# A change to a kernel

A Trainium2 kernel in raw Bass. Each change is traced through the code before it is run; then its result is given, and at the end why.

## The inputs

From the reference program:

~~~python
D_MODEL = 1024
BATCH = 1
SEQ = 1024
DEPTH = 1
DEC_BATCH = 8
DEC_SEQ = 16
PAST_LEN = 128
CHUNK = 64
Q_BLOCK = 128
HEAD_DIM = 64
SB_HEADS = 8
FOX_HEADS = 8
SB_WIDTH = SB_HEADS * HEAD_DIM
FOX_WIDTH = FOX_HEADS * HEAD_DIM
IN_WIDTH = 3 * SB_WIDTH + 3 * FOX_WIDTH + FOX_HEADS
N_GROUPS = 4
EXPERTS_PER_GROUP = 4
N_EXPERTS = N_GROUPS * EXPERTS_PER_GROUP
TOP_K = 2
EXPERT_HIDDEN = 256
N_MOD = 6
RMS_EPS = 1e-6
kernel_name = 'stickbreak_fox_hmoe_stream_step'
_drawn_inputs = setup_inputs
def setup_inputs(seed: int = 0) -> dict:
    key = jax.random.key(seed)
    ks = jax.random.split(key, 32)
    f32 = jnp.float32
    def nrm(k, shape, scale):
        return jax.random.normal(k, shape, f32) * scale
    d = D_MODEL
    return {
        'x_prompt': nrm(ks[0], (BATCH, SEQ, d), 1.0),
        'x_sample': nrm(ks[1], (DEC_BATCH, DEC_SEQ, d), 1.0),
        'cache_sb_k': nrm(ks[2], (DEPTH, DEC_BATCH, SB_HEADS, PAST_LEN, HEAD_DIM), 1.0),
        'cache_sb_v': nrm(ks[3], (DEPTH, DEC_BATCH, SB_HEADS, PAST_LEN, HEAD_DIM), 1.0),
        'cache_fox_k': nrm(ks[4], (DEPTH, DEC_BATCH, FOX_HEADS, PAST_LEN, HEAD_DIM), 1.0),
        'cache_fox_v': nrm(ks[5], (DEPTH, DEC_BATCH, FOX_HEADS, PAST_LEN, HEAD_DIM), 1.0),
        'cache_fox_logf': jax.nn.log_sigmoid(2.0 + nrm(ks[6], (DEPTH, DEC_BATCH, FOX_HEADS, PAST_LEN), 1.0)),
        'c_prompt': nrm(ks[7], (BATCH, d), 1.0),
        'c_sample': nrm(ks[8], (DEC_BATCH, d), 1.0),
        'w_ada': nrm(ks[9], (DEPTH, d, N_MOD * d), d ** -0.5),
        'b_ada': nrm(ks[10], (DEPTH, N_MOD * d), 0.01),
        'g_mix': 1.0 + nrm(ks[11], (DEPTH, d), 0.02),
        'w_in': nrm(ks[12], (DEPTH, d, IN_WIDTH), d ** -0.5),
        'b_f': 2.0 + nrm(ks[13], (DEPTH, FOX_HEADS), 0.1),
        'w_ba': nrm(ks[14], (DEPTH, SB_WIDTH, d), SB_WIDTH ** -0.5),
        'w_bb': nrm(ks[15], (DEPTH, FOX_WIDTH, d), FOX_WIDTH ** -0.5),
        'w_gate': nrm(ks[16], (DEPTH, d, 2 * d), d ** -0.5),
        'b_gate': nrm(ks[17], (DEPTH, 2 * d), 0.01),
        'w_out': nrm(ks[18], (DEPTH, d, d), d ** -0.5),
        'g_moe': 1.0 + nrm(ks[19], (DEPTH, d), 0.02),
        'w_rg': nrm(ks[20], (DEPTH, d, N_GROUPS), d ** -0.5),
        'b_rg': nrm(ks[21], (DEPTH, N_GROUPS), 0.01),
        'w_re': nrm(ks[22], (DEPTH, d, N_EXPERTS), d ** -0.5),
        'b_re': nrm(ks[23], (DEPTH, N_EXPERTS), 0.01),
        'w1': nrm(ks[24], (DEPTH, N_EXPERTS, d, EXPERT_HIDDEN), d ** -0.5),
        'w3': nrm(ks[25], (DEPTH, N_EXPERTS, d, EXPERT_HIDDEN), d ** -0.5),
        'w2': nrm(ks[26], (DEPTH, N_EXPERTS, EXPERT_HIDDEN, d), EXPERT_HIDDEN ** -0.5),
        'g_final': 1.0 + nrm(ks[27], (d,), 0.02),
    }
def setup_inputs(seed=0):
    import zlib
    import numpy as np
    out = dict(_drawn_inputs(seed))
    spreads = {}
    factors = {'b_gate': 22.662,
     'b_rg': 55.438,
     'b_re': 60.634,
     'g_final': 30.141,
     'g_mix': 2.779,
     'cache_fox_logf': 2.843,
     'g_moe': 3.749}
    for name, (base, spread) in spreads.items():
        noise = np.random.default_rng([zlib.crc32(name.encode()), seed]).standard_normal(out[name].shape)
        drawn = base * np.exp(spread * noise) if base else spread * noise
        out[name] = __import__('jax').numpy.asarray(drawn.astype(out[name].dtype))
    for name, factor in factors.items():
        out[name] = (out[name] * factor).astype(out[name].dtype)
    return out
~~~

## The kernel

This version passes the check below. Parts that the changes do not touch are left out, as marked.

~~~python
import concourse.bass as bass
from concourse import mybir
from contextlib import ExitStack
F32 = mybir.dt.float32
F32R = mybir.dt.float32r
BF16 = mybir.dt.bfloat16
I32 = mybir.dt.int32
ACT = mybir.ActivationFunctionType
ALU = mybir.AluOpType
AX = mybir.AxisListType.X
P = 128
D = 1024
KD = D // P
# ... lines 14 to 16 left out
TT = T // P
# ... lines 18 to 24 left out
NG, EG, NE, EH = 4, 4, 16, 256
# ... lines 26 to 28 left out
LO = 32
EPS = 1e-6
class Count:
    def __init__(self, sem, base=0):
        self.sem, self.base, self.n = sem, base, 0
# ... lines 34 to 41 left out
def program(nc, x_prompt, x_sample, cache_sb_k, cache_sb_v, cache_fox_k, cache_fox_v, cache_fox_logf,
# ... lines 43 to 61 left out
        def sem(name):
            taken.append(nc.alloc_semaphore(f"{stage}_{name}"))
            return taken[-1]
        if stage != "all":
            ctx.callback(give_back)
        sb = lambda name, shape, dt=F32: ctx.enter_context(nc.sbuf_tensor(f"{stage}_{name}", shape, dt))
        return sb, sem
    with top:
        sb, sem = holder(top, "all")
        ident = sb("ident", [P, P])
# ... lines 72 to 77 left out
        TB = top.enter_context(nc.psum_tensor("TB", [P, 2, 512], F32))
        def stage_pre(hhi, hlo, both, wvhi, wvlo, z):
            ctx = ExitStack()
            with ctx:
# ... lines 82 to 84 left out
                W = LO + NR
# ... lines 86 to 92 left out
                fw = sb("fw", [P, KD, LO + H], F32R)
# ... lines 94 to 163 left out
                def _(pool):
                    step = Count(consts)
                    step.inc(pool.memset(ident[:], 0.0))
                    step.then_wait(pool, pool.memset(eps[:], EPS))
                    step.then_wait(pool, pool.affine_select(out=ident[:], in_=ident[:], compare_op=ALU.not_equal, fill=1.0, base=0,
                                                            pattern=[[-1, P]], channel_multiplier=1))
                    step.inc(pool.tensor_copy(identb[:], ident[:]))
# ... lines 171 to 173 left out
                def _(pe):
                    pe.wait_ge(consts, CONSTS)
                    pe.wait_ge(c_ready, 1)
                    for k in range(KD):
                        m = pe.transpose(G[:, 4, k * 16:k * 16 + NR], csig[:, k * P:(k + 1) * P], ident[0:NR, 0:NR])
                    m.then_inc(c_turned, 1)
                    pe.wait_ge(small_in, 48)
                    pe.transpose(G[:, 5, 0:NV], vrow[:, :], ident[0:NV, 0:NV]).then_inc(vec_turned, 1)
                    def products(c):
# ... lines 183 to 189 left out
                        for kk in range(2):
                            k = 2 * (c % 4) + kk
                            for q, w in enumerate((whi, wlo)):
                                m = pe.matmul(TB[0:W, n % 2, :], both[:, k, :], w[c % len(w)][:, kk, :], start=k == 0 and q == 0, stop=k == KD - 1 and q == 1)
                        m.then_inc(chunk_done, 1)
                    def turn_ada(n):
                        pe.wait_ge(ada_row, n + 1)
                        for j in range(4):
                            m = pe.transpose(TB[:, n % 2, j * 64:j * 64 + W], ada[n % 2][:, j * P:(j + 1) * P], ident[0:W, 0:W])
                        m.then_inc(ada_turned, 1)
                    def turn_x(t):
# ... lines 201 to 203 left out
                        for k in range(KD):
                            m = pe.transpose(G[:, 2 * (t % 2) + k // 4, (k % 4) * P:(k % 4 + 1) * P], xrow[t % NX][:, k * P:(k + 1) * P], ident[:])
                        m.then_inc(turned, 1)
                    def part(k):
                        pe.wait_ge(hi_ready, k + 1)
                        pe.wait_ge(lo_ready, k + 1)
                        for q, a in enumerate((hhi, hlo)):
                            for c in range(NC):
                                m = pe.matmul(G[0:LO + H, 3 + c, 0:CH], fw[:, k, :], a[:, k, c * CH:(c + 1) * CH],
# ... lines 213 to 240 left out
                def _(act):
# ... lines 242 to 248 left out
                    def take_x(t):
                        if not on_dve(t):
                            act.wait_ge(turned, t + 1)
                            act.activation(xT[:, :, t * P:(t + 1) * P], banks(t), ACT.Copy).then_inc(x_act, 1)
                    def high_v(c):
                        act.wait_ge(raw_in[at_v[c] % 4], 16 * (at_v[c] // 4 + 1))
                        act.activation(wvhi[:, 2 * c:2 * c + 2, :], raw[at_v[c] % 4][:], ACT.Copy).then_inc(v_hi, 1)
                    def high_w(c):
# ... lines 257 to 259 left out
                        act.activation(whi[c % NW][:], raw[at_w[c] % 4][:], ACT.Copy).then_inc(w_hi, 1)
                    def take_ada(n):
# ... lines 262 to 264 left out
                        act.activation(ada[n % 2][:], TB[0:W, n % 2, :], ACT.Copy).then_inc(ada_row, 1)
# ... lines 266 to 268 left out
                    def high(k):
                        act.wait_ge(done_dve if k % 2 else done_act, k // 2 + 1)
                        act.wait_ge(late_ready, k // 4 + 1)
                        act.activation(hhi[:, k, :], xT[:, k, :], ACT.Copy).then_inc(hi_ready, 1)
# ... lines 273 to 275 left out
                    act.activation(both[:, :, 0:NR], c_cols, ACT.Copy).then_inc(both_hi, 1)
# ... lines 277 to 290 left out
                    act.activation(fw[:, :, 0:H], fraw[:], ACT.Copy).then_inc(f_hi, 1)
# ... lines 292 to 311 left out
                def _(dve):
# ... lines 313 to 315 left out
                    def finish(n):
                        half, r = GROUPS[n]
                        dve.wait_ge(ada_turned, n + 1)
                        src = TB[:, n % 2, 0:4 * 64].rearrange("p (k n) -> p k n", n=64)
# ... lines 320 to 323 left out
                        if r == 0:
                            dve.tensor_tensor(a, src[:, :, LO:W], a, ALU.add).then_inc(ada_ready, 1)
                        else:
                            step.then_wait(dve, dve.tensor_tensor(a, src[:, :, LO:W], a, ALU.add))
# ... lines 328 to 358 left out
                    for t in range(TT):
                        scale(t)
                        if t == 0:
                            dve.wait_ge(both_hi, 1)
                            dve.tensor_copy(cT, c_cols)
                            dve.tensor_tensor(both[:, :, LO:W], c_cols, both[:, :, 0:NR].bitcast(F32), ALU.subtract).then_inc(both_lo, 1)
# ... lines 365 to 379 left out
                    dve.tensor_tensor(fw[:, :, LO:LO + H], fraw[:], fw[:, :, 0:H].bitcast(F32), ALU.subtract).then_inc(f_lo, 1)
# ... lines 381 to 400 left out
                    dve.tensor_tensor(tokens(z[:]), G[LO:LO + H, 3:6, 0:CH], tokens(z[:]), ALU.add)
        def stage_project(hhi, hlo, both, wvhi, wvlo, z, first_q, first_in, last_gate, last_out):
            ctx = ExitStack()
            with ctx:
# ... lines 405 to 490 left out
                def turned_k(m, part):
                    return (TB[:, 0, :], TB[:, 1, :], TB[:, 0, 0:P])[part]
# ... lines 493 to 622 left out
                def _(pe):
                    def turn_k(u, part):
# ... lines 625 to 632 left out
                        for b in range(4 * part, min(4 * part + 4, TT)):
                            x = pe.transpose(turned_k(m, part)[:, (b % 4) * P:(b % 4 + 1) * P], src[:, b * P:(b + 1) * P], ident[:])
                        x.then_inc(k_turned, 1)
                    def turn_cache(c):
# ... lines 637 to 641 left out
                        for b in range(NB):
                            x = pe.transpose(TB[:, b // 4, (b % 4) * P:(b % 4 + 1) * P], cache[c % 2][:, b, :], ident[:])
                        x.then_inc(c_turned, 1)
                    for u in range(1, NU):
# ... lines 646 to 653 left out
                        for k in range(KD):
# ... lines 655 to 660 left out
                            elif kind[0] == "a":
                                for q, w in enumerate((wvhi, wvlo)):
                                    m = pe.matmul(G[0:LO + NR, g, :], both[:, k, :], w[:, k, :], start=k == 0 and q == 0, stop=k == KD - 1 and q == 1)
# ... lines 664 to 679 left out
                def _(act):
                    def high(c):
# ... lines 682 to 688 left out
                        act.activation(hi, src, ACT.Copy).then_inc(w_hi, 1)
                    for u in range(NU):
# ... lines 691 to 703 left out
                        if kind[0] == "v":
# ... lines 705 to 707 left out
                            act.activation(tok[n % 2][:].rearrange("p (c n) -> p c n", n=512), banks(u), ACT.Copy).then_inc(ev_act, 1)
                        elif kind[0] == "q":
# ... lines 710 to 712 left out
                            act.activation(three(qrow[n % 2]), src, ACT.Copy, scale=scale_of(kind)).then_inc(ev_act, 1)
                        elif kind[0] == "k":
# ... lines 715 to 720 left out
                            act.activation(three(full[m % 2]), src, ACT.Copy).then_inc(ev_act, 1)
# ... lines 722 to 731 left out
                def _(dve):
# ... lines 733 to 759 left out
                    for u in range(NU):
# ... lines 761 to 775 left out
                        if c is not None:
# ... lines 777 to 779 left out
                            dve.tensor_copy(past[c % 2][:].rearrange("p (c n) -> p c n", n=512), TB[:, 0:2, :]).then_inc(c_taken, 1)
                        if kind[0] == "a":
# ... lines 782 to 789 left out
                            ins = dve.tensor_tensor(st[:, 0:512], G[LO:LO + NR, 3 * (u % 2), :], st[:, 0:512], ALU.add)
# ... lines 791 to 794 left out
        def stage_items(yhi, ylo, first_q, first_in, last_out, early):
            ctx = ExitStack()
            with ctx:
# ... lines 798 to 867 left out
                def _(pool):
# ... lines 869 to 873 left out
                    step.inc(pool.tensor_copy(unit[:, SEQ:WIDE], ident[:]))
# ... lines 875 to 944 left out
                def _(pe):
# ... lines 946 to 985 left out
                    def turn(n):
# ... lines 987 to 991 left out
                        for c in range(uses[n + 1] - uses[n]):
# ... lines 993 to 995 left out
                            for i, (b, e) in enumerate(squares[4 * c:4 * c + 4]):
                                m = pe.transpose(TB[:, x % 2, i * P:(i + 1) * P], S[n % (AHEAD + 1)][:, e, b * P:(b + 1) * P], ident[:])
# ... lines 998 to 1029 left out
                def _(act):
# ... lines 1031 to 1052 left out
                    def take(n):
                        if n >= 2:
                            act.wait_ge(pv_done, n - 1)
                        for c in range(uses[n + 1] - uses[n]):
                            x, k = uses[n] + c, min(4, 2 * nblocks(n) - 4 * c)
                            act.wait_ge(turned, x + 1)
                            act.activation(WT[n % 2][:, 4 * c:4 * c + k, :].rearrange("p b n -> p (b n)"), TB[:, x % 2, 0:k * P],
                                           ACT.Copy).then_inc(t_taken, 1)
                    def high_y(n):
# ... lines 1062 to 1064 left out
                        act.activation(yhi[:, pr, t0 * P:t0 * P + w], G[:, 4 + y_use(n) % 2, 0:w], ACT.Copy).then_inc(y_hi, 1)
                    act.wait_ge(last_out, 16)
                    for i in range(-AHEAD, NS + 3):
# ... lines 1068 to 1080 left out
                        if i == EARLY_AT:
                            act.wait_ge(early_in, 32)
                            act.activation(hi0[:], raw0[:], ACT.Copy).then_inc(early_split, 1)
# ... lines 1084 to 1142 left out
        def stage_merge(yhi, ylo, mhi, mlo, oraw, early, q_place, owhi, owlo):
            ctx = ExitStack()
            with ctx:
# ... lines 1146 to 1201 left out
                def _(act):
                    def high(n):
# ... lines 1204 to 1206 left out
                        act.activation(whi[n % 4], wraw[n % 4], ACT.Copy).then_inc(w_hi, 1)
                    def split_out(chunks):
                        for c in chunks:
                            act.activation(owhi[:, 2 * c:2 * c + 2, 0:512], oraw[c][:], ACT.Copy).then_inc(o_hi, 1)
                    def high_mix(i):
                        act.wait_ge(mix_ready, i + 1)
                        act.activation(mhi[:, i, :], sg[2 * i % 4][:], ACT.Copy).then_inc(mix_hi, 1)
# ... lines 1214 to 1279 left out
                    t = i - NB - 2
                    sp.dma_start(self.x1[t][:], x1_d[t * P:(t + 1) * P, :]).then_inc(self.x1_in[t], 16)
        class First:
            def __init__(self, plain):
                flat = plain[:].rearrange("p a k n -> p (a k n)")
                self.ur = flat[:, 0:2 * KD * 2 * EH].rearrange("p (s k n) -> p s k n", s=2, n=2 * EH)
                self.dr = flat[:, 8 * D:12 * D].rearrange("p (s k n) -> p s k n", s=2, n=D)
                self.hg = [flat[:, (12 + j) * D:(13 + j) * D] for j in range(4)]
                self.row = lambda r: flat[:, r * D:(r + 1) * D]
                self.taken = [nc.alloc_semaphore(f"first_{n}") for n in ("u00", "u01", "u10", "u11", "d0", "d1", "g0", "g1", "g2", "g3")]
                self.u_in, self.d_in, self.hg_in = (self.taken[0:2], self.taken[2:4]), self.taken[4:6], self.taken[6:10]
                self.w1v, self.w3v = (w[0].rearrange("e (k p) n -> p e k n", p=P) for w in (w1, w3))
                self.w2v = w2[0].rearrange("e (k p) n -> p e k n", p=P)
            def gather(self, pool, n, tok, h2_d):
                pool.indirect_dma_start(self.hg[n % 4], None, h2_d, bass.IndirectOffsetOnAxis(ap=tok[:, n:n + 1], axis=0)).then_inc(self.hg_in[n % 4], 16)
            def raw_up(self, side, c):
                return self.ur[:, bass.ds(side, 1), c * (KD // 2):(c + 1) * (KD // 2), :].rearrange("p a k n -> p (a k) n")
            def raw_down(self, side):
                return self.dr[:, bass.ds(side, 1)].rearrange("p a k n -> p (a k) n")
            def load_up(self, sp, n, c, expert, side, new):
                ks = slice(c * (KD // 2), (c + 1) * (KD // 2))
                for col, wv in ((0, self.w1v), (EH, self.w3v)):
                    sp.dma_start(self.ur[:, bass.ds(side, 1), ks, col:col + EH].rearrange("p a k n -> p (a k) n"),
                                 wv[:, bass.ds(expert, 1), ks].rearrange("p a k n -> p (a k) n"), cond=new).then_inc(self.u_in[n % 2][c], 16)
            def load_down(self, sp, n, expert, side, new):
                sp.dma_start(self.raw_down(side), self.w2v[:, bass.ds(expert, 1)].rearrange("p a k n -> p (a k) n"), cond=new)\
                  .then_inc(self.d_in[n % 2], 16)
        def stage_tail(mhi, mlo, gate_w, gate_b, gate_row, raw, tile_expert, tile_side, token, dest, share, whi, wlo, staged, first):
            ctx = ExitStack()
            with ctx:
                sb, sem = holder(ctx, "tail")
                mod = sb("mod", [P, 3, D])
                NCOL = 6
                maps = mod[:].rearrange("p c n -> p (c n)").bitcast(BF16)
                at = maps[:, 0:2 * TT * P].rearrange("p (m n) -> p m n", n=P)
                to = maps[:, 2 * TT * P:2 * TT * (P + NCOL * SLOT_TILES)].rearrange("p (m c n) -> p m c n", c=NCOL, n=SLOT_TILES)
                weights = sb("weights", [P, 2, TT])
                wp = sb("wp", [P, 3, 2 * TT], BF16)
                w_rest = sb("w_rest", [P, 2, 2 * TT])
                spare = sb("spare", [P, 2])
                te2 = sb("te2", [P, SLOT_TILES])
                x1 = [sb(f"x1{j}", [P, D]) for j in range(3)]
# ... lines 1322 to 1328 stand in the diff
                tri = sb("tri", [P, P])
                jl = sb("jl", [P, SLOT_TILES])
                cols = sb("cols", [P, P], BF16)
                fresh = sb("fresh", [P, NE, TT])
                total = sb("total", [P, NE, TT])
                ones = sb("ones", [P, P])
                sl_b = sb("sl_b", [P, 2 * TT], BF16)
                row_id = sb("row_id", [P, 1])
                tile_id = sb("tile_id", [P, 2 * TT])
                f9 = lambda name, *s: sb(name, [P, TT, *s])
                gmax, geq, oh_g, prod16, esel = f9("gmax"), f9("geq", 4), f9("oh_g", 4), f9("prod16", 4, 4), f9("esel", 4)
                m1, m2, oh1, oh2, e2, gsum = f9("m1"), f9("m2"), f9("oh1", 4), f9("oh2", 4), f9("e2", 4), f9("gsum")
                X1, X2, M, DD = f9("X1", 4, 4), f9("X2", 4, 4), f9("M", NE), f9("DD", NE)
                cnt = sb("cnt", [P, NE])
                cnt_i = sb("cnt_i", [P, NE], I32)
                ends = sb("ends", [P, NE])
                zero16 = sb("zero16", [P, NE])
                cmp = sb("cmp", [P, SLOT_TILES, NE - 1])
                te = sb("te", [P, SLOT_TILES])
                sl = sb("sl", [P, 2, TT])
                sl_n = sb("sl_n", [P, 2 * TT], I32)
                sl_j = sb("sl_j", [P, 2 * TT])
                w_in_ = [sem(f"w_in{j}") for j in range(4)]
                tiles_known = sem("tiles_known")
                x_in = [sem(f"x_in{j}") for j in range(3)]
                mod_in = {(r, s): sem(f"mod_in{r}{s}") for r in (2, 3, 4) for s in range(2)}
                wr_in, bias_in, consts = sem("wr_in"), sem("bias_in"), sem("consts")
                w_hi, w_lo, prod_done, gated, x1_ready, squared, rooted, inverted, scaled, h2_ready = (
# ... lines 1357 to 1362 stand in the diff
                m_ready, prefix, onehot, counted = sem("m_ready"), sem("prefix"), sem("onehot"), sem("counted")
                weights_known, tile_onehot, w_step, w_onehot = sem("weights_known"), sem("tile_onehot"), sem("w_step"), sem("w_onehot")
                gate_w_in, gate_b_in = [sem(f"gate_w_in{c}") for c in range(4)], sem("gate_b_in")
                gate_done, gate_taken, gate_out = sem("gate_done"), sem("gate_taken"), sem("gate_out")
                row_onehot, w_split, shared = sem("row_onehot"), sem("w_split"), sem("shared")
                block = ctx.enter_context(nc.Block())
                wv = w_out[0].rearrange("(k p) n -> p k n", p=P)
                NCH, SPLIT, LOW_SPLIT = 8, 3, 1
                late = lambda t: t // (TT - 1)
                NR = NB + 1
                rows_of = {r: (mod[:, r - 2, :], raw[r - 2][:].rearrange("p k n -> p (k n)")) for r in (2, 3, 4)}
                def chunk(b, c):
                    return b[:, 2 * (c % 4):2 * (c % 4) + 2, c // 4 * 512:(c // 4 + 1) * 512]
                def raw_chunk(c):
                    return raw[c][:] if c < 4 else chunk(staged, c)
                @block.sync
                def _(sp):
                    def load_w(c):
                        sp.dma_start(raw_chunk(c), chunk(wv, c)).then_inc(w_in_[c % 4], 16)
                    def load_x(t):
                        if t >= 3:
                            sp.wait_ge(x1_out[t % 3], 16 * (t // 3))
                        src = x_prompt[0, t * P:(t + 1) * P, :] if t < TT - 1 else x_sample.rearrange("b i n -> (b i) n")
                        sp.dma_start(x1[t % 3][:], src).then_inc(x_in[t % 3], 16)
                    def load_mod(r, s):
                        dst = rows_of[r][s]
                        if s == 0:
                            sp.dma_start(dst, ada_d[r, 0:1, :].to_broadcast([P, D])).then_inc(mod_in[r, s], 16)
                        else:
                            if r - 2 >= LOW_SPLIT:
                                sp.wait_ge(w_lo, r - 1 - LOW_SPLIT)
                            for b in range(NB):
                                sp.dma_start(dst[b * NQ:(b + 1) * NQ, :], ada_d[r, b + 1:b + 2, :].to_broadcast([NQ, D])).then_inc(mod_in[r, s], 16)
                    for c in range(4, NCH):
                        load_w(c)
                    load_mod(2, 0)
                    load_x(0)
                    load_mod(4, 0)
# ... lines 1401 to 1406 stand in the diff
                    sp.dma_start(bias[:, NG:NG + NE], b_re.to_broadcast([P, NE])).then_inc(bias_in, 16)
                    def load_gate():
                        sp.wait_ge(prod_done, TT)
                        wa_v = w_ada[0].rearrange("(k p) n -> p k n", p=P)
                        for c in range(4):
                            sp.dma_start(gate_w[:, 2 * c:2 * c + 2, :], wa_v[:, 2 * c:2 * c + 2, 5 * D:6 * D]).then_inc(gate_w_in[c], 16)
                        sp.dma_start(gate_b, b_ada[:, 5 * D:6 * D]).then_inc(gate_b_in, 16)
                    for t in range(TT):
                        if t == TT - 1:
                            load_gate()
                        sp.wait_ge(x1_ready, t + 1)
                        sp.dma_start(x1_d[t * P:(t + 1) * P, :], x1[t % 3][:]).then_inc(x1_out[t % 3], 16)
                        sp.wait_ge(h2_ready, t + 1)
                        sp.dma_start(h2_d[t * P:(t + 1) * P, :], h2[t % 2][:]).then_inc(h2_out[t % 2], 16)
                        if 1 <= t and t + 2 < TT:
                            load_x(t + 2)
                        if t == 1:
                            for r in (2, 4, 3):
                                load_mod(r, 1)
                    for j in range(3):
                        sp.wait_ge(x1_out[j], 16 * 3)
                    for j in range(2):
                        sp.wait_ge(h2_out[j], 16 * ((TT + 1 - j) // 2))
                    sp.wait_ge(tiles_known, 1)
                    expert, side = Values(sp, tile_expert, NE - 1), Values(sp, tile_side, 1, 0)
                    first.load_up(sp, 0, 0, expert[0], side[0], None)
                    first.load_up(sp, 0, 1, expert[0], side[0], None)
                    first.load_down(sp, 0, expert[0], side[0], None)
                    sp.wait_ge(gate_taken, 1)
                    sp.dma_start(ada_d[5], gate_row).then_inc(gate_out, 16)
                    sp.wait_ge(gate_out, 16)
# ... lines 1438 to 1443 stand in the diff
                    step.then_wait(pool, pool.memset(fresh[:], 1.0))
                    step.inc(pool.memset(fresh[:, :, 0], 0.0))
                    step.inc(pool.iota(w4[:], [[-1, 4]], base=4, channel_multiplier=0, allow_small_or_imprecise_dtypes=True))
                    step.inc(pool.iota(jl[:], [[1, SLOT_TILES]], base=0, channel_multiplier=0, allow_small_or_imprecise_dtypes=True))
                    step.inc(pool.iota(cols[:], [[1, P]], base=0, channel_multiplier=0, allow_small_or_imprecise_dtypes=True))
                    step.inc(pool.iota(spare[:, 0:1], [[0, 1]], base=T, channel_multiplier=1, allow_small_or_imprecise_dtypes=True))
                    step.inc(pool.iota(spare[:, 1:2], [[0, 1]], base=-T, channel_multiplier=-1, allow_small_or_imprecise_dtypes=True))
                    step.inc(pool.iota(row_id[:], [[0, 1]], base=0, channel_multiplier=1, allow_small_or_imprecise_dtypes=True))
                    step.then_wait(pool, pool.iota(tile_id[:].rearrange("p (c t) -> p c t", c=2), [[0, 2], [1, TT]], base=0, channel_multiplier=0,
                                                   allow_small_or_imprecise_dtypes=True))
                    step.inc(pool.affine_select(out=tri[:], in_=tri[:], compare_op=ALU.is_ge, fill=0.0, base=0,
                                                pattern=[[-1, P]], channel_multiplier=1))
                    for t in range(TT):
                        if t == 0:
                            pool.wait_ge(mod_in[3, 0], 16)
                        if t < TT - 1:
                            pool.wait_ge(scaled, t + 1)
                            pool.tensor_tensor(h2[t % 2][:], h2[t % 2][:], rows_of[3][0], ALU.add).then_inc(h2_ready, 1)
                    flat_w = weights[:].rearrange("p c t -> p (c t)")
                    part = Count(w_step)
                    pool.wait_ge(weights_known, 2)
                    part.then_wait(pool, pool.tensor_copy(wp[:, 0, :], flat_w))
                    part.then_wait(pool, pool.tensor_tensor(w_rest[:, 0, :], flat_w, wp[:, 0, :], ALU.subtract))
                    part.then_wait(pool, pool.tensor_copy(wp[:, 1, :], w_rest[:, 0, :]))
                    part.then_wait(pool, pool.tensor_tensor(w_rest[:, 1, :], w_rest[:, 0, :], wp[:, 1, :], ALU.subtract))
                    pool.tensor_copy(wp[:, 2, :], w_rest[:, 1, :]).then_inc(w_split, 1)
                @block.tensor
                def _(pe):
                    def out(t, halves=(0, 1)):
                        for half in halves:
                            if t >= 2:
                                pe.wait_ge(gated, t - 1)
                            for k in range(KD):
                                if t < 2 and k % 2 == 0 and 4 * half + k // 2 >= LOW_SPLIT:
                                    pe.wait_ge(w_lo, 4 * half + k // 2 + 1 - LOW_SPLIT)
                                for q, (a, w) in enumerate(((mhi, whi), (mhi, wlo), (mlo, whi))):
                                    m = pe.matmul(G[:, 2 * (t % 2) + half, :], a[:, k, t * P:(t + 1) * P], w[:, k, half * 512:(half + 1) * 512],
                                                  start=k == 0 and q == 0, stop=k == KD - 1 and q == 2)
                        if halves[-1] == 1:
                            m.then_inc(prod_done, 1)
                    def turn(t):
                        pe.wait_ge(h2_ready, t + 1)
                        if t:
                            pe.wait_ge(h2T_ready, t)
# ... lines 1488 to 1500 stand in the diff
                        if k % 2 == 0:
                            pe.wait_ge(gate_w_in[k // 2], 16)
                        for half in range(2):
                            pe.matmul(G[0:NR, 2 + half, :], cT[:, k, :], gate_w[:, k, half * 512:(half + 1) * 512], start=k == 0, stop=False)
                    def gate_bias():
                        pe.wait_ge(gate_b_in, 16)
                        for half in range(2):
                            m = pe.matmul(G[0:NR, 2 + half, :], ones[0:1, 0:NR], gate_b[:, half * 512:(half + 1) * 512], start=False, stop=True)
                        m.then_inc(gate_done, 1)
                    def one_hot(bank, c):
                        for i in range(2 * TT):
                            m = pe.matmul(TB[:, bank, 0:3 * SLOT_TILES], at[:, i, :], to[:, i, c:c + 3, :].rearrange("p c n -> p (c n)"),
                                          start=i == 0, stop=i == 2 * TT - 1)
                        return m
                    out(0, (0,))
                    out(1, (0,))
                    out(0, (1,))
                    out(1, (1,))
                    for t in range(TT + 2):
# ... lines 1520 to 1530 stand in the diff
                    pe.wait_ge(m_ready, 1)
                    pe.matmul(TB[:, 1, 0:TT * NE], tri[:], M[:].rearrange("p t e -> p (t e)"), start=True, stop=True)
                    pe.matmul(TB[:, 1, 256:256 + TT * NE], ones[:], M[:].rearrange("p t e -> p e t"), start=True, stop=True).then_inc(prefix, 1)
                    for k in range(3, KD):
                        gate(k)
                    gate_bias()
                    pe.wait_ge(onehot, 1)
                    pe.wait_ge(row_onehot, 1)
                    one_hot(0, 0).then_inc(counted, 1)
                    pe.wait_ge(w_onehot, 3)
                    one_hot(1, 3).then_inc(shared, 1)
                @block.scalar
                def _(act):
                    def high(c):
                        if c >= 4:
                            act.wait_ge(w_in_[c % 4], 16)
                        act.activation(chunk(whi, c), raw_chunk(c), ACT.Copy).then_inc(w_hi, 1)
# ... lines 1548 to 1567 stand in the diff
                    act.wait_ge(consts, 13)
                    act.wait_ge(tile_onehot, 1)
                    act.activation(to[:, :, 2, :], to[:, :, 0, :], ACT.Copy, scale=row_id[:, 0:1]).then_inc(row_onehot, 1)
                    act.wait_ge(gate_done, 1)
                    act.activation(gate_row.rearrange("p (c n) -> p c n", c=2), G[0:NR, 2:4, :], ACT.Copy).then_inc(gate_taken, 1)
                @block.vector
                def _(dve):
                    def low(c):
                        if c >= SPLIT:
                            dve.wait_ge(w_hi, c + 1 - SPLIT)
                        dve.tensor_tensor(chunk(wlo, c), raw_chunk(c), chunk(whi, c).bitcast(F32), ALU.subtract).then_inc(w_lo, 1)
                    def residual(t):
                        h, x = h2[t % 2], x1[t % 3]
                        if t == 0 or t == TT - 1:
                            dve.wait_ge(mod_in[2, late(t)], 16 if t == 0 else 16 * NB)
                        dve.wait_ge(prod_done, t + 1)
                        if t >= 2:
                            dve.wait_ge(h2_out[t % 2], 16 * (t // 2))
                            dve.wait_ge(h2_turned, t - 1)
                        dve.tensor_tensor(h[:].rearrange("p (c n) -> p c n", n=512), G[:, 2 * (t % 2):2 * (t % 2) + 2, :],
                                          rows_of[2][late(t)].rearrange("p (c n) -> p c n", n=512), ALU.mult).then_inc(gated, 1)
                        dve.wait_ge(gated, t + 1)
                        dve.wait_ge(x_in[t % 3], 16 * (t // 3 + 1))
                        dve.tensor_tensor(x[:], x[:], h[:], ALU.add).then_inc(x1_ready, 1)
                    def norm(t):
                        if t == 0 or t == TT - 1:
                            dve.wait_ge(mod_in[4, late(t)], 16 if t == 0 else 16 * NB)
                        dve.wait_ge(rooted, t + 1)
                        dve.reciprocal(ss[:, t:t + 1], ss[:, t:t + 1]).then_inc(inverted, 1)
                        dve.wait_ge(inverted, t + 1)
                        dve.scalar_tensor_tensor(h2[t % 2][:], x1[t % 3][:], ss[:, t:t + 1], rows_of[4][late(t)], ALU.mult, ALU.mult).then_inc(scaled, 1)
                        if t == TT - 1:
                            dve.wait_ge(mod_in[3, 1], 16 * NB)
# ... lines 1601 to 1606 stand in the diff
                        residual(t)
                        norm(t)
                    step = Count(dve_step)
                    def do(ins):
                        step.then_wait(dve, ins)
                    def over4(v):
                        return v.unsqueeze(2).to_broadcast([P, TT, 4])
                    def first_max(oh, v, m, t4):
                        do(dve.tensor_reduce(m, v, AX, ALU.max))
                        do(dve.tensor_tensor(oh, v, over4(m), ALU.is_equal))
                        do(dve.tensor_tensor(oh, oh, w4[:].unsqueeze(1).to_broadcast([P, TT, 4]), ALU.mult))
                        do(dve.tensor_reduce(t4, oh, AX, ALU.max))
                        do(dve.tensor_tensor(oh, oh, over4(t4), ALU.is_equal))
                    dve.wait_ge(consts, 13)
                    dve.wait_ge(bias_in, 32)
                    dve.wait_ge(logits, TT)
                    do(dve.tensor_tensor(L[:], TB[:, 0, 0:TT * 32].rearrange("p (t n) -> p t n", n=32)[:, :, 0:NG + NE],
                                         bias[:].unsqueeze(1).to_broadcast([P, TT, NG + NE]), ALU.add))
                    g = L[:, :, 0:NG]
                    first_max(oh_g[:], g, gmax[:], gsum[:])
                    dve.tensor_tensor(geq[:], g, over4(gmax[:]), ALU.subtract).then_inc(exp_in, 1)
                    e44 = L[:, :, NG:NG + NE].rearrange("p t (g j) -> p t g j", j=EG)
                    do(dve.tensor_tensor(prod16[:], e44, oh_g[:].unsqueeze(3).to_broadcast([P, TT, 4, 4]), ALU.mult))
                    do(dve.tensor_reduce(esel[:], prod16[:].rearrange("p t g j -> p t j g"), AX, ALU.add))
                    first_max(oh1[:], esel[:], m1[:], gmax[:])
                    do(dve.scalar_tensor_tensor(e2[:], oh1[:], -3.0e38, esel[:], ALU.mult, ALU.add))
                    first_max(oh2[:], e2[:], m2[:], gmax[:])
                    dve.tensor_tensor(m2[:], m2[:], m1[:], ALU.subtract).then_inc(exp2_in, 1)
                    for X, oh in ((X1, oh1), (X2, oh2)):
                        do(dve.tensor_tensor(X[:], oh_g[:].unsqueeze(3).to_broadcast([P, TT, 4, 4]),
                                             oh[:].unsqueeze(2).to_broadcast([P, TT, 4, 4]), ALU.mult))
                    flat = lambda X: X[:].rearrange("p t g j -> p t (g j)")
                    dve.tensor_tensor(M[:], flat(X1), flat(X2), ALU.add).then_inc(m_ready, 1)
                    dve.wait_ge(exp_out, 1)
                    do(dve.tensor_reduce(gsum[:], geq[:], AX, ALU.add))
                    dve.wait_ge(exp2_out, 1)
                    do(dve.tensor_scalar(m1[:], m2[:], 1.0, None, ALU.add))
                    do(dve.tensor_tensor(m1[:], m1[:], gsum[:], ALU.mult))
                    dve.reciprocal(weights[:, 0, :], m1[:]).then_inc(weights_known, 1)
                    dve.wait_ge(weights_known, 1)
                    dve.tensor_tensor(weights[:, 1, :], weights[:, 0, :], m2[:], ALU.mult).then_inc(weights_known, 1)
                    dve.wait_ge(prefix, 1)
                    do(dve.tensor_tensor_scan(total[:].rearrange("p e t -> p (e t)"), fresh[:].rearrange("p e t -> p (e t)"),
                                              TB[:, 1, 256:256 + TT * NE], 0.0, ALU.mult, ALU.add))
# ... lines 1651 to 1655 left out
                    m15 = [P, SLOT_TILES, NE - 1]
                    do(dve.tensor_tensor(cmp[:], ends[:, 0:NE - 1].unsqueeze(1).to_broadcast(m15), jl[:].unsqueeze(2).to_broadcast(m15), ALU.is_le))
                    do(dve.tensor_reduce(te[:], cmp[:], AX, ALU.add))
# ... lines 1659 to 1668 left out
                    do(dve.tensor_tensor(DD[:], TB[:, 1, 0:TT * NE].rearrange("p (t e) -> p t e", e=NE), total[:].rearrange("p e t -> p t e"), ALU.add))
                    do(dve.scalar_tensor_tensor(DD[:], cnt[:].unsqueeze(1).to_broadcast([P, TT, NE]), float(P), DD[:], ALU.mult, ALU.add))
                    for c, X in enumerate((X1, X2)):
                        do(dve.tensor_tensor(flat(X), flat(X), DD[:], ALU.mult))
                        do(dve.tensor_reduce(sl[:, c, :], flat(X), AX, ALU.add))
# ... lines 1674 to 1689 left out
                    col = lambda bank, c: TB[:, bank, c * SLOT_TILES:(c + 1) * SLOT_TILES]
# ... lines 1691 to 1699 left out
        def stage_experts(tile_expert, tile_side, tok, dest, share, first, last):
            ctx = ExitStack()
            with ctx:
# ... lines 1703 to 1728 left out
                places = [G[:, 0:2, :], G[:, 2:4, :], G[:, 4:6, :], TB[:, 0:2, :]]
# ... lines 1730 to 1747 left out
                def _(sp):
                    experts = Values(sp, tile_expert, NE - 1)
# ... lines 1750 to 1812 left out
                def _(pe):
                    def turn_rows(n):
# ... lines 1815 to 1817 left out
                        for k in range(KD):
                            m = pe.transpose(G[:, k // 4, (k % 4) * P:(k % 4 + 1) * P], hg[n % 4][:, k * P:(k + 1) * P], ident[:])
# ... lines 1820 to 1833 left out
                    def turn_act(n):
# ... lines 1835 to 1837 left out
                        for k in range(2):
                            m = pe.transpose(TB[:, n % 2, k * P:(k + 1) * P], sg[n % 2][:, k * P:(k + 1) * P], ident[:])
# ... lines 1840 to 1853 left out
                    def place_x1(t):
# ... lines 1855 to 1866 left out
                        for c in range(2):
                            pe.matmul(places[t % 4][:, c, :], ident[:], by_half(x1[t])[:, c, :], start=True, stop=False)
                    def add_y(t):
                        pe.wait_ge(weighed, t + 1)
                        for c in range(2):
                            m = pe.matmul(places[t % 4][:, c, :], ident[:], by_half(y[t])[:, c, :], start=False, stop=True)
# ... lines 1873 to 1890 left out
                def _(act):
                    def high_up(n, c):
# ... lines 1893 to 1896 left out
                        for part in pieces(n):
                            act.activation(half(uhi[j], c)[:, part, :], raw_up(side[n], c)[:, part, :], ACT.Copy).then_inc(u_hi, 1)
                    def high_rows(n):
# ... lines 1900 to 1902 left out
                        act.activation(ghi[n % 2][:].rearrange("p (c k) n -> p c (k n)", c=2), turned_g, ACT.Copy).then_inc(g_hi, 1)
# ... lines 1904 to 1908 left out
                    def high_down(n):
# ... lines 1910 to 1912 left out
                        act.activation(dhi[n % 2][:], raw_down(side[n]), ACT.Copy).then_inc(d_hi, 1)
                    def high_act(n):
# ... lines 1915 to 1917 left out
                        act.activation(ahi[n % 2][:].rearrange("p k n -> p (k n)"), TB[:, n % 2, 0:EH], ACT.Copy).then_inc(a_hi, 1)
                    def take(n):
# ... lines 1920 to 1922 left out
                        act.activation(yo[n % 2][:, 0:512], G[:, 4, :], ACT.Copy).then_inc(y_act, 1)
# ... lines 1924 to 1951 left out
                def _(dve):
# ... lines 1953 to 1972 left out
                    def low_act(n):
                        j = n % 2
                        dve.wait_ge(a_hi, n + 1)
                        dve.tensor_tensor(alo[j][:].rearrange("p k n -> p (k n)"), TB[:, j, 0:EH],
# ... lines 1977 to 2030 left out
        with nc.sbuf_tensor("both", [P, KD, LO + NB + 1], F32R) as both, nc.sbuf_tensor("zf", [H, T], F32) as zf:
# ... lines 2032 to 2078 left out
~~~

## The check

Each version is built for the chip and then run in the instruction-level simulator with its race detector on. The run must end, and the outputs must be finite and agree with the reference within bounds. A version can fail by a data race, a semaphore race, a deadlock, NaN or inf, wrong values, a read of memory that it has not written, or a refusal by the build. The simulator fills memory that was never written with NaN and refuses most reads of bytes that still belong to an earlier tile.

## Change 1, to the kernel above

~~~diff
--- before.py
+++ after.py
@@ -1322,7 +1322,9 @@
                 h2 = [sb(f"h2{j}", [P, D]) for j in range(2)]
                 h2T = [sb(f"h2T{j}", [P, KD, P]) for j in range(2)]
                 ss = sb("ss", [P, TT])
-                wr = sb("wr", [P, KD, NG + NE])
+                wr = sb("wr", [P, KD, LO])
+                pick = sb("pick", [P, LO])
+                strips = [sb(f"strips{j}", [P, P]) for j in range(2)]
                 bias = sb("bias", [P, NG + NE])
                 L = sb("L", [P, TT, NG + NE])
                 w4 = sb("w4", [P, 4])
@@ -1357,6 +1359,7 @@
                     sem("w_hi"), sem("w_lo"), sem("prod_done"), sem("gated"), sem("x1_ready"), sem("squared"), sem("rooted"), sem("inverted"),
                     sem("scaled"), sem("h2_ready"))
                 h2_turned, h2T_ready, logits = sem("h2_turned"), sem("h2T_ready"), sem("logits")
+                wr_clear, pick_ready, strip_done, strip_taken = sem("wr_clear"), sem("pick_ready"), sem("strip_done"), sem("strip_taken")
                 x1_out = [sem(f"x1_out{j}") for j in range(3)]
                 h2_out = [sem(f"h2_out{j}") for j in range(2)]
                 dve_step, exp_in, exp_out, exp2_in, exp2_out = sem("dve_step"), sem("exp_in"), sem("exp_out"), sem("exp2_in"), sem("exp2_out")
@@ -1401,6 +1404,7 @@
                     load_mod(3, 0)
                     load_x(1)
                     load_x(2)
+                    sp.wait_ge(wr_clear, 1)
                     sp.dma_start(wr[:, :, 0:NG], w_rg[0].rearrange("(k p) n -> p k n", p=P)).then_inc(wr_in, 16)
                     sp.dma_start(wr[:, :, NG:NG + NE], w_re[0].rearrange("(k p) n -> p k n", p=P)).then_inc(wr_in, 16)
                     sp.dma_start(bias[:, 0:NG], b_rg.to_broadcast([P, NG])).then_inc(bias_in, 16)
@@ -1438,6 +1442,7 @@
                 @block.gpsimd
                 def _(pool):
                     step = Count(consts)
+                    pool.memset(wr[:], 0.0).then_inc(wr_clear, 1)
                     step.inc(pool.memset(tri[:], -1.0))
                     step.inc(pool.memset(zero16[:], 0.0))
                     step.inc(pool.memset(ones[:], 1.0))
@@ -1488,13 +1493,21 @@
                         for k in range(KD):
                             m = pe.transpose(G[:, 4 + k // 4, (k % 4) * P:(k % 4 + 1) * P], h2[t % 2][:, k * P:(k + 1) * P], ident[:])
                         m.then_inc(h2_turned, 1)
+                    def strip(t):
+                        if t == 0:
+                            pe.wait_ge(wr_in, 32)
+                        if t:
+                            pe.wait_ge(strip_taken, t)
+                        pe.wait_ge(h2T_ready, t + 1)
+                        for k in range(KD):
+                            j = k % 4
+                            m = pe.matmul(TB[LO * j:LO * j + LO, 1, t % 2 * P:(t % 2 + 1) * P], wr[:, k, :], h2T[t % 2][:, k, :], start=k < 4, stop=k >= 4)
+                        m.then_inc(strip_done, 1)
                     def logit(t):
                         if t == 0:
-                            pe.wait_ge(wr_in, 32)
-                        pe.wait_ge(h2T_ready, t + 1)
-                        for k in range(KD):
-                            m = pe.matmul(TB[:, 0, t * 32:t * 32 + NG + NE], h2T[t % 2][:, k, :], wr[:, k, :], start=k == 0, stop=k == KD - 1)
-                        m.then_inc(logits, 1)
+                            pe.wait_ge(pick_ready, 1)
+                        pe.wait_ge(strip_taken, t + 1)
+                        pe.matmul(TB[:, 0, t * 32:t * 32 + NG + NE], strips[t % 2][:], pick[:, 0:NG + NE], start=True, stop=True).then_inc(logits, 1)
                     def gate(k):
                         if k == 0:
                             pe.wait_ge(gated, TT - 1)
@@ -1520,11 +1533,14 @@
                         if 2 <= t < TT:
                             out(t)
                         if t == TT:
-                            logit(t - 2)
+                            strip(t - 2)
                         if 1 <= t <= TT:
                             turn(t - 1)
                         if t >= 2 and t != TT:
-                            logit(t - 2)
+                            strip(t - 2)
+                        if t >= 3:
+                            logit(t - 3)
+                    logit(TT - 1)
                     for k in range(3):
                         gate(k)
                     pe.wait_ge(consts, 13)
@@ -1548,20 +1564,29 @@
                     def root(t):
                         act.wait_ge(x1_ready, t + 1)
                         if t >= 2:
-                            act.wait_ge(logits, t - 1)
+                            act.wait_ge(strip_done, t - 1)
                         act.activation(h2T[t % 2][:].rearrange("p k n -> p (k n)"), x1[t % 3][:], ACT.Square, accum_out=ss[:, t:t + 1]).then_inc(squared, 1)
                         act.wait_ge(squared, t + 1)
                         act.activation(ss[:, t:t + 1], ss[:, t:t + 1], ACT.Sqrt, bias=eps[:, 0:1], scale=1.0 / D).then_inc(rooted, 1)
                     def take(t):
                         act.wait_ge(h2_turned, t + 1)
                         act.activation(h2T[t % 2][:], G[:, 4:6, :].rearrange("p c (k n) -> p (c k) n", n=P), ACT.Copy).then_inc(h2T_ready, 1)
+                    def take_strip(t):
+                        act.wait_ge(strip_done, t + 1)
+                        if t >= 2:
+                            act.wait_ge(logits, t - 1)
+                        act.activation(strips[t % 2][:], TB[:, 1, t % 2 * P:(t % 2 + 1) * P], ACT.Copy).then_inc(strip_taken, 1)
                     for c in range(SPLIT, NCH):
                         high(c)
-                    for t in range(TT + 1):
+                    for t in range(TT + 2):
                         if t < TT:
                             root(t)
-                        if t >= 1:
+                        if t == TT:
+                            take_strip(t - 2)
+                        if 1 <= t <= TT:
                             take(t - 1)
+                        if t >= 2 and t != TT:
+                            take_strip(t - 2)
                     for s_in, s_out, v in ((exp_in, exp_out, geq[:]), (exp2_in, exp2_out, m2[:])):
                         act.wait_ge(s_in, 1)
                         act.activation(v, v, ACT.Exp).then_inc(s_out, 1)
@@ -1601,6 +1626,7 @@
                             dve.wait_ge(scaled, TT)
                             dve.wait_ge(h2_ready, TT - 1)
                             dve.tensor_tensor(h2[t % 2][:], h2[t % 2][:], rows_of[3][1], ALU.add).then_inc(h2_ready, 1)
+                    dve.tensor_reduce(pick[:], ident[:].rearrange("p (j n) -> p n j", n=LO), AX, ALU.add).then_inc(pick_ready, 1)
                     for c in range(LOW_SPLIT, NCH):
                         low(c)
                     for t in range(TT):
~~~

### Trace

1. Hunks in order.
 - Allocation: `wr` grows from [P, KD, 20] to [P, KD, 32]; `pick` [P, 32] and two `strips` [P, P] are new.
 - Semaphores: `wr_clear`, `pick_ready`, `strip_done`, `strip_taken`.
 - SP: `sp.wait_ge(wr_clear, 1)` before the two `wr` loads.
 - Pool: `pool.memset(wr[:], 0.0)` comes first.
 - PE functions: `strip(t)` writes TB bank 1, columns `t % 2 * P` onward, in four partition quadrants. `logit(t)` multiplies `strips` by `pick` into TB bank 0.
 - PE loop: strips take the old logit places, logits lag by one, and `logit(TT - 1)` follows the loop.
 - ACT: `root` waits on `strip_done`, `take_strip` is new, and the loop runs to TT + 2.
 - DVE: one `tensor_reduce` builds `pick` from `ident`.

2. Does the arithmetic still give the logits? For k, the stationary operand `wr[:, k, :]` is [128, 32] and the moving operand `h2T[t % 2][:, k, :]` is [128, 128 tokens]. The output is therefore [32, 128], matching `TB[LO * j:LO * j + LO, 1, ...]` with j = k % 4. Quadrant 0 gets k = 0 and 4, quadrant 3 gets k = 3 and 7. After 8 matmuls, row 32j+n holds the partial sum of logit n over chunks j and j+4.
 `pick[p, n]` is the sum over j of `ident[p, 32j + n]`, which is 1 exactly when p % 32 == n. `logit` computes strips.T @ pick, so out[token, n] sums the four partials. The 20 columns land at t*32, where DVE reads `[:, :, 0:NG + NE]`. The values agree up to fp32 rounding order.

3. Do the start flags destroy open groups? k = 0..3 have start=True, each in its own quadrant of bank 1, while the other quadrants' groups are open. The Trainium skill's PSUM page says `first_mm` clears the bank only on the quadrants written, and that groups in different quadrants are independent. M = 32 starting at 0, 32, 64, 96 touches exactly one quadrant each. k = 4..7 have start=False and find the bits set by their own quadrant's first matmul. The alternate column half of the bank loses its bits at strip(t+1), but its groups are closed and its data is kept. In bank 0 every logit is a single start-and-stop matmul, so clearing bits there loses nothing.

4. Are the operands legal? The output start partition selects the column tile, at 0/32/64/96, and each output has 32 rows. The row side starts at partition 0 with all 128 rows, so all four tiles are column tiles of one row tile; sharing a bank is allowed among these. Output width is 128 fp32, ending at column 256 at most. `logit` uses a 128x128 stationary and a 20-column moving operand, both F32. The reduce reads `ident` as [P, 32, 4] and writes [P, 32], all fp32 SBUF. The memset and `wr` are SBUF, legal for Pool.

5. Could NaN come through the padding columns 20..31 of `wr`? `pool.memset(wr[:], 0.0).then_inc(wr_clear, 1)` covers all 32 columns, SP waits on it, then two loads fill 0:4 and 4:20 and raise `wr_in` to 32. PE waits `wr_in >= 32` at t == 0, the full count of both DMAs. The zeros are ordered through SP's wait and the DMA. Padding rows of each strip are thus 0, and all 128 strip rows are written. Every partition of `strips` is filled by ACT from a written quadrant.
 `pick` is produced before DVE's loop; `logit(0)` waits `pick_ready`. `ident` was completed in an earlier stage and is already used by `turn`.

6. Does the constants count move? The wr memset increments `wr_clear` rather than `step`, so `wait_ge(consts, 13)` keeps its meaning.

7. First trips, TT = 9. PE: t=1 turn(0); t=2 out(2), turn(1), strip(0); t=3 out(3), turn(2), strip(1), logit(0). ACT: t=0 root(0); t=1 root(1), take(0); t=2 root(2), take(1), take_strip(0); t=3 root(3), take(2), take_strip(1).
 root(2) waits `strip_done >= 1`. strip(0) sits behind turn(1), which needs h2_ready 2 and h2T_ready 1. These come from root(1) with norm(1) and from take(0), all before root(2). out(2) needs gated 1. No cycle. strip(1) needs strip_taken 1 from take_strip(0), and h2T_ready 2 from take(1); root(3) is not required for either. turn(2) needs h2_ready 3, which rests on root(2), already passed.

8. Middle trip, t=5. PE: out(5), turn(4), strip(3), logit(2). ACT: root(5) waits strip_done 4, which is strip(3). turn(4) before it needs root(4) and take(3), both in ACT trip 4. strip(3) needs strip_taken 3 from take_strip(2), also ACT trip 4. Then ACT take(4), take_strip(3) waiting strip_done 4 and logits 2. logit(1) was issued in PE trip 4. The chain advances.

9. Last trips. PE t=9: strip(7), turn(8), logit(6). ACT t=9: take_strip(7), take(8). strip(7) needs strip_taken 7 from ACT trip 8 and h2T_ready 8 from take(7). take_strip(7) needs logits 6, given by logit(5) in PE trip 8. turn(8) needs h2_ready 9 and h2T_ready 8. PE t=10: strip(8) needs strip_taken 8 and h2T_ready 9; logit(7) follows. ACT t=10: take_strip(8) needs strip_done 9, logits 7 from logit(6). logit(8) needs strip_taken 9. `logits` reaches 9, what DVE awaits as `logits, TT`.

10. Are buffers reused safely? root(t) overwrites `h2T[t % 2]` as Square's output; its last reader is now strip(t-2), and `strip_done >= t - 1` covers exactly that. take_strip(t) overwrites `strips[t % 2]`, last read by logit(t-2), and `logits >= t - 1` covers it. In PSUM, strip(t) waits `strip_taken >= t`, so ACT's read of strip t-1 is over before PE touches bank 1, even though the columns differ. This matters because a collision goes by bank and quadrant. While ACT reads strip(t), PE may run logit in bank 0 or transposes in G 4 and 5, different banks.
 strip_done sits on k = 7 alone; the TensorE page states that matmuls complete in program order, which covers quadrants 0 to 2.

11. Does the later use of bank 1 conflict? The `tri` and `ones` matmuls wait `m_ready`, which follows DVE's `logits` 9, hence logit(8), hence strip_taken 9. The last ACT read is over. DVE's bank 0 read starts only after logit(8). Gates write G 2 and 3 after their `gated` wait.

12. Is any semaphore ambiguous? Each new one has one incrementing engine: Pool, DVE, PE, ACT. Each wait names a cumulative value. SP's new wait precedes no load Pool's memset depends on.

13. Space: `wr` adds 384 bytes per partition, `pick` 128, `strips` 1024, in all 1536. The total cannot be formed from the printed lines; growth is small.

14. No fault follows. The riskiest new access is strip(t) writing bank 1 beside ACT's read of the other half, closed by `pe.wait_ge(strip_taken, t)`; next are the four interleaved groups, closed by the per-quadrant zero region. Remaining doubt lies in the unseen SBUF total and in the builder's handling of column tiles. The forecast is a pass.

Verdict before the run: it passes the check (chance of passing: 85 in 100).

### Result

The version passed the check. It also gave the right result on a Trainium2 chip.

## Why change 1 passed

A near version failed with a data race:

~~~text
PsumBankConflict: PSUM bank conflict (core 0): PE WRITE(TB) and the earlier Activation READ(TB) both use PSUM bank 7, partitions 0-31, and nothing orders them: the earlier instruction is Activation instruction #572 and engine PE is only synchronized with Activation instructions through #571.
Prior Instruction I-10746 : ACT Activation wait:S[tail_strip_done]>=1 out=[dt.float32@tail_strips0_set:[[128, 128], [1, 128]]] in=[dt.float32@TB_set+512:[[1024, 128], [1, 128]], 0, 1, 0] func=ActivationFunctionType.Copy  update:S[tail_strip_taken]++1
[cut]
~~~

From that version to this one:

~~~diff
--- before.py
+++ after.py
@@ -1497,6 +1497,6 @@
                         if t == 0:
                             pe.wait_ge(wr_in, 32)
-                        if t >= 2:
-                            pe.wait_ge(strip_taken, t - 1)
+                        if t:
+                            pe.wait_ge(strip_taken, t)
                         pe.wait_ge(h2T_ready, t + 1)
                         for k in range(KD):
~~~

The weakest place is TB bank 1, which PE fills while ACT may still be reading it. `strip(t)` writes columns `t % 2 * P` onward and `take_strip` reads the other half, but the Trainium skill's PSUM page sets the hazard by bank and 32-partition quadrant, so alternating halves protects nothing. `if t:` with `pe.wait_ge(strip_taken, t)` makes PE wait until the previous strip has been read.

The near version waited only from t = 2, for `strip_taken` at `t - 1`. `strip(1)` therefore had only `h2T_ready` at 2, raised by `take(1)`. In ACT trip 2, `take(1)` comes just before `take_strip(0)`. The message names the read: Activation #572, `wait:S[tail_strip_done]>=1`, out `tail_strips0_set`, in `TB_set+512`, which is `take_strip(0)`. PE was synchronized through #571, which is likely `take(1)`. The PE write is likely the first matmul of `strip(1)`, k = 0, the one on partitions 0-31. `strip(2)` to `strip(7)` there trailed by one in the same way; `strip(8)` was covered by its `h2T_ready` wait, because in trip TT `take_strip(7)` comes before `take(8)`.

The four interleaved groups also hold: k = 0 to 3 start in separate quadrants and k = 4 to 7 add to the same ones, and the skill's zero region is per bank and quadrant.

The trace in hindsight. The forecast was right. Step 10 decided it: it takes `strip_taken >= t` as the guard of bank 1 "even though the columns differ", which is the near version's failure. Steps 3 and 4 close the quadrant groups. Step 7 takes TT = 9 although the line for T is left out; 1024 prompt rows plus 8 times 16 sample rows give 1152, or 9 tiles. Step 13 rests on an SBUF total that is not printed, and its growth of 384 + 128 + 1024 = 1536 bytes recounts correctly. The pass settles the space and the builder's handling of the column tiles; the chip run gave the right result too.

To carry over. When a change makes PE write one part of a PSUM bank while another engine evacuates a different part, check for a wait on the previous evacuation by bank and quadrant, since alternating column halves do not separate the accesses.
